# A change to a kernel

A Trainium2 kernel in Tile. Each change is traced through the code before it is run; then its result is given, and at the end why.

## The inputs

From the reference program:

~~~python
D_MODEL = 1024
BATCH = 1
SEQ = 256
DEPTH = 2
CHUNK = 64
N_BRANCH = 3
POOL_GROUPS = 4
POOL_GW = 128
POOL_W = POOL_GROUPS * POOL_GW
POOL_WINDOWS = (2, 4, 8, 16)
ML_HEADS = 4
ML_DH = 128
ML_W = ML_HEADS * ML_DH
CONV_W = 4
FOX_HEADS = 8
FOX_DH = 64
FOX_W = FOX_HEADS * FOX_DH
Q_BLOCK = 128
D_FF = 2816
N_EXPERTS = 8
TOP_K = 2
D_FF_EXPERT = 3584
MOE_BLOCK = 128
NORM_EPS = 1e-6
IN_SIZES = (POOL_W, ML_W, ML_W, ML_W, ML_W, ML_HEADS, ML_HEADS, FOX_W, FOX_W, FOX_W, FOX_HEADS, N_BRANCH * D_MODEL)
IN_W = sum(IN_SIZES)
N_DENSE = (DEPTH + 1) // 2
N_MOE = DEPTH // 2
DEPTH_2 = 1
HEAD_DIM = 64
RWKV_HEADS = 6
RWKV_W = RWKV_HEADS * HEAD_DIM
D_DECAY_LORA = 64
D_AAA_LORA = 64
D_GATE_LORA = 128
RWKV_SPLITS = (RWKV_W, RWKV_W, RWKV_W, D_DECAY_LORA, D_AAA_LORA, D_GATE_LORA)
RWKV_COLS = sum(RWKV_SPLITS)
GN_EPS = 64e-5
NSA_Q_HEADS = 6
NSA_KV_GROUPS = 2
NSA_Q_PER_KV = NSA_Q_HEADS // NSA_KV_GROUPS
NSA_W = NSA_Q_HEADS * HEAD_DIM
NSA_N_BRANCH = 3
CMP_LEN = 32
def setup_inputs(seed=0):
    out = dict(first_inputs(seed))
    for name, value in second_inputs(seed + 1).items():
        if name != "x":
            out[name + "_2"] = value
    return out
def setup_inputs(seed=0):
    import zlib
    import numpy as np
    out = dict(_drawn_inputs(seed))
    spreads = {}
    factors = {'ml_b_i': 64.0,
     'post_mix_norm_2': 3.577,
     'pre_ffn_norm_2': 3.566,
     'post_ffn_norm_2': 18.462,
     'rw_k_k_2': 27.071,
     'rw_k_a_2': 4.239,
     'rw_gn_w_2': 4.492,
     'rw_gn_b_2': 5.612,
     'cmp_pe_k_2': 64.0,
     'cmp_pe_v_2': 8.0,
     's5_lam_re_2': 64.0,
     's5_lam_im_2': 26.096,
     's5_log_dt_2': 27.136,
     's5_b_re_2': 37.088,
     's5_b_im_2': 36.808,
     's5_c_re_2': 35.6,
     's5_c_im_2': 36.2,
     'conv_b_2': 3.63,
     'ple_norm_2': 35.787}
    for name, (base, spread) in spreads.items():
        noise = np.random.default_rng([zlib.crc32(name.encode()), seed]).standard_normal(out[name].shape)
        drawn = base * np.exp(spread * noise) if base else spread * noise
        out[name] = __import__('jax').numpy.asarray(drawn.astype(out[name].dtype))
    for name, factor in factors.items():
        out[name] = (out[name] * factor).astype(out[name].dtype)
    return out
~~~

## The kernel

This version passes the check below. Parts that the changes do not touch are left out, as marked.

~~~python
import math
from contextlib import ExitStack, contextmanager
import numpy as np
import concourse.bass as bass
import concourse.tile as tile
from concourse import mybir
from concourse._compat import with_exitstack
F32 = mybir.dt.float32
F32R = mybir.dt.float32r
I32 = mybir.dt.int32
U32 = mybir.dt.uint32
U8 = mybir.dt.uint8
# ... lines 13 to 15 left out
P = 128
T = 256
D = 1024
EPS = 1e-6
BIG = 1e30
NT1 = 10
NRAW, NHL, NW = 3, 2, 6
MIX_UNITS = (1, 2, 3, 4, 5, 6, 0, 7, 8, 9, 10)
# ... lines 24 to 26 left out
        self.at = {}
        self.parts = []
        self.n = 0
    def add(self, name, a):
        a = np.asarray(a, np.float32)
        a = a.reshape(a.shape[0], -1)
        if a.shape[0] < P:
            a = np.concatenate([a, np.zeros((P - a.shape[0], a.shape[1]), np.float32)], 0)
        self.at[name] = (self.n, a.shape[1])
        self.parts.append(a)
        self.n += a.shape[1]
    def array(self):
        return np.ascontiguousarray(np.concatenate(self.parts, 1))
def cols_of(v):
    return np.asarray(v).reshape(-1, P).T
# ... lines 42 to 50 left out
class Seen:
    def __init__(self, ctx, tc, aps, at):
        self.ctx, self.tc, self.nc, self.aps = ctx, tc, tc.nc, aps
        self.at = at
        self.sets = {}
        self.early = []
        self.n = 0
        nc = self.nc
        e = ctx.enter_context
# ... lines 60 to 66 stand in the diff
        self.constants("c0", self.cst)
        self.ident = self.col("ident")
        self.mhalf = self.cst.tile([P, 16], F32, name="mhalf")
        nc.gpsimd.memset(self.mhalf, -0.5)
    @contextmanager
# ... lines 72 to 86 stand in the diff
        (queue or self.nc.scalar).dma_start(t, a)
        self.sets[name] = t
    def name(self, s):
        self.n += 1
        return f"{s}_{self.n}"
    def col(self, name, rows=slice(0, P)):
        rows = slice(0, rows) if isinstance(rows, int) else rows
        where, o, n = self.at[name]
        return self.sets[where][rows, o : o + n]
    def psA(self, shape):
        return self.ps.tile(shape, F32, tag="A", bufs=self.banks["A"], name=self.name("A"))
    def psB(self, shape):
        return self.ps.tile(shape, F32, tag="B", bufs=self.banks["B"], name=self.name("B"))
    def psN(self, shape):
        return self.ps.tile(shape, F32, tag="N", bufs=self.banks["N"], name=self.name("N"))
    def ahead(self, aps):
        for ap in aps:
            raw = self.slot("raw", 2048, F32)
            self.nc.sync.dma_start(raw, ap)
            self.early.append(raw)
    def unit(self, ap, n=2048, own=False):
        nc = self.nc
        place = self.own_slot if own else self.slot
        if self.early and not own:
            raw = self.early.pop(0)
        else:
            raw = place("raw", n, F32)
# ... lines 114 to 121 stand in the diff
    def own_slot(self, tag, n, dt):
        return self.act.tile([P, n], dt, tag=tag + "+", bufs=self.more[tag], name=self.name(tag))
    def slot(self, tag, n, dt):
        base, more = self.depth[tag][0], self.more.get(tag, 0)
        i = self.depth[tag][1]
        self.depth[tag][1] = (i + 1) % (base + more)
        pool, t, b = (self.ring, tag, base) if i < base else (self.act, tag + "+", more)
        return pool.tile([P, n], dt, tag=t, bufs=b, name=self.name(tag))
# ... lines 130 to 147 left out
        for k, tb in order:
# ... lines 149 to 157 left out
    def rstd(self, ss, n, count, eps):
        nc = self.nc
        r = self.act.tile([P, n], F32, tag=f"rstd{n}", bufs=4, name=self.name("rstd"))
        nc.gpsimd.tensor_scalar(r, ss, 1.0 / count, eps, op0=ALU.mult, op1=ALU.add)
        nc.gpsimd.tensor_tensor(r, r, self.mhalf[:, 0:n], op=ALU.pow)
        return r
    def sumsq(self, out, x, junk):
        nc = self.nc
        nc.vector.scalar_tensor_tensor(junk, x, 1.0, x, op0=ALU.mult, op1=ALU.mult, accum_out=out)
    def meansq(self, out, src):
        j = self.act.tile([P, 512], F32, tag=self.junk[0], bufs=self.junk[1], name=self.name("sqj"))
        for i in range(0, src.shape[-1], 512):
            n = i // 512
            self.nc.scalar.activation(j, src[:, i : i + 512], AF.Square, scale=D**-0.5, accum_out=out[:, n : n + 1])
    def halves(self, tag="msq"):
        t = self.cst.tile([P, 2, 2], F32, tag=tag, bufs=2, name=self.name(tag))
        return t
    def rms(self, m):
        r = self.cst.tile([P, 1], F32, tag="rms", bufs=8, name=self.name("rms"))
        self.nc.vector.tensor_scalar(r, m[:, 0:1], EPS, m[:, 1:2], op0=ALU.add, op1=ALU.add)
        self.nc.gpsimd.tensor_tensor(r, r, self.mhalf[:, 0:1], op=ALU.pow)
        return r
# ... lines 180 to 183 left out
    def make_T(self, src, nk, gain=None, tag="xT", bufs=1):
        hl = self.act.tile([P, 2, nk, T], F32R, tag=tag, bufs=bufs, name=self.name(tag))
        self.fill_T(hl, src, range(nk), gain)
        return hl[:, 0], hl[:, 1]
    def fill_T(self, hl, src, ks, gain=None):
        nc = self.nc
        hi, lo = hl[:, 0], hl[:, 1]
        for k0 in ks[::2]:
            ps = self.psB([P, 2, T])
# ... lines 193 to 195 left out
            if gain is None or isinstance(gain, float):
                g = 1.0 if gain is None else gain
                h, q, l = hi[:, k0 : k0 + 2], ps, lo[:, k0 : k0 + 2]
                nc.scalar.activation(h, q, AF.Copy, scale=g)
                nc.vector.scalar_tensor_tensor(l, q, g, h.bitcast(F32), op0=ALU.mult, op1=ALU.subtract)
            else:
                for k in (k0, k0 + 1):
                    h, q, l = hi[:, k], ps[:, k - k0], lo[:, k]
# ... lines 204 to 217 stand in the diff
        ws = A[f"ws{l}"]
        xs = A[f"xs{l}"]
        br = A[f"br{l}"]
        wo = A[f"wo{l}"]
        def tile_(shape, tag, dt=F32, bufs=1):
            return act.tile(shape, dt, tag=tag, bufs=bufs, name=self.name(tag))
# ... lines 224 to 226 left out
        hT = self.norm_T(x, self.col(f"mix_g{l}"), msq)
# ... lines 228 to 230 left out
        nc.vector.tensor_tensor(wgl, wgs, wgh.bitcast(F32), op=ALU.subtract)
        gp = self.psB([36, T])
        for k in range(8):
            self.mm3(gp, wgh[:, k], wgl[:, k], hT[0][:, k], hT[1][:, k], k == 0, k == 7)
# ... lines 235 to 262 left out
        for tb in range(2):
# ... lines 264 to 275 left out
        for tb in range(2):
            nc.vector.tensor_copy(fv[tb], o[tb])
        selc = tile_([12, 12, P], "selc", F32R)
        for h0, n, v in ((0, 4, 1.0), (4, 8, -8.0)):
            rows = self.ident[0:12, h0 : h0 + n].unsqueeze(2).to_broadcast([12, n, P])
# ... lines 281 to 301 left out
        def rows(i, step, put):
            outs = [self.psA([P, 512]) for _ in range(2)]
            for kh in range(2):
                self.xs_unit(self.unit(xs[i + kh]), hT, 4 * kh, outs, kh == 0, kh == 1)
                if step is not None:
                    next(step, None)
            for tb in range(2):
                put(tb, outs[tb])
        def put_pool(tb, o):
            nc.scalar.copy(pu[tb], o)
        def put_v(tb, o):
            nc.gpsimd.memset(mv[tb][:, :, P : P + 4], 1.0)
            nc.scalar.copy(mv[tb][:, :, 0:P], o.rearrange("p (h d) -> p h d", h=4))
# ... lines 315 to 318 left out
        def gate(i, nb, step=None):
            def put(tb, o):
                g = tile_([P, 512], "gt", bufs=8)
# ... lines 322 to 328 stand in the diff
            if step is not None:
                next(step, None)
            c = slice(nb * 512, nb * 512 + 512)
            for tb in range(2):
                g = gates[i, nb, tb]
                if (nb, tb) not in done[0]:
                    done[0].add((nb, tb))
                    nc.vector.scalar_tensor_tensor(mg[tb][:, c], g, 1.0, o[tb], op0=ALU.add, op1=ALU.mult)
                else:
                    nc.vector.scalar_tensor_tensor(g, g, 1.0, o[tb], op0=ALU.add, op1=ALU.mult)
                    e = nc.vector if last else nc.gpsimd
                    e.tensor_tensor(mg[tb][:, c], mg[tb][:, c], g, op=ALU.add)
# ... lines 341 to 343 left out
        rows(4, fox_steps, put_pool)
# ... lines 345 to 349 left out
        for _ in fox_steps:
# ... lines 351 to 357 left out
        for _ in ml_steps:
# ... lines 359 to 366 left out
        for _ in pool_steps:
# ... lines 368 to 371 left out
        mT = tile_([P, 2, 8, T], "xT", F32R)
# ... lines 373 to 376 left out
        msq = self.halves()
# ... lines 378 to 382 left out
    def fox(self, fqk, fv, Fh, selc, out, tile_):
# ... lines 384 to 403 left out
        def values(h, ps, fsum):
# ... lines 405 to 409 left out
            pT = tile_([P, 3, P], "pT", bufs=2)
# ... lines 411 to 417 left out
        prev = None
        for h in range(8):
# ... lines 420 to 422 left out
            prev = now
# ... lines 424 to 426 left out
    def mlstm(self, mqk, mv, mo, Mh, selc, acol, em, tile_):
# ... lines 428 to 447 left out
        def values(h, pt):
# ... lines 449 to 458 left out
            ss = tile_([P, 2], "m_ss", bufs=2)
# ... lines 460 to 468 left out
        prev = None
        for h in range(4):
# ... lines 471 to 473 left out
            prev = now
# ... lines 475 to 477 left out
    def pooled(self, pu, wgrp, scale, y, tile_):
# ... lines 479 to 493 left out
        prev = None
        for g in range(4):
# ... lines 496 to 498 left out
            prev = now
# ... lines 500 to 502 left out
    def ffn(self, x, msq, beside=iter(())):
        nc = self.nc
        gu, dn = self.aps["ffgu"], self.aps["ffdn"]
        hT = self.norm_T(x, self.col("ffn_g0"), msq)
# ... lines 507 to 527 left out
        msq = self.halves()
        for tb in range(2):
# ... lines 530 to 532 left out
    def split(self, a):
# ... lines 534 to 536 left out
        nc.scalar.copy(ah, a)
        nc.vector.tensor_tensor(al, a, ah.bitcast(F32), op=ALU.subtract)
        return ah, al
    def down(self, ab, w, acc, start, stop):
# ... lines 541 to 544 left out
        for k, tb in order:
            s = slice(tb * P, tb * P + P)
            for cb in range(2):
                c = slice(cb * 512, cb * 512 + 512)
                self.mm3(acc[tb][cb], ah[:, k, s], al[:, k, s], wh[:, k, c], wl[:, k, c], start and k == 0, stop and k == 1)
    def moe(self, x, msq, coming=()):
        nc, act = self.nc, self.act
        gain = self.col("ffn_g1")
        def tile_(shape, tag, dt=F32, bufs=1):
            return act.tile(shape, dt, tag=tag, bufs=bufs, name=self.name(tag))
# ... lines 555 to 561 stand in the diff
        hT = self.make_T(xn, 8, gain)
        xnh = tile_([P, 2, D], "xnh", F32R)
        xnl = tile_([P, 2, D], "xnl", F32R)
        for tb in range(2):
            nc.scalar.copy(xnh[:, tb], xn[tb])
            nc.vector.tensor_tensor(xnl[:, tb], xn[tb], xnh[:, tb].bitcast(F32), op=ALU.subtract)
# ... lines 568 to 570 left out
        nc.vector.tensor_tensor(wrs[:, :, 1], wr, wrs[:, :, 0].bitcast(F32), op=ALU.subtract)
# ... lines 572 to 575 left out
        lp = self.psB([16, T])
        for k in range(8):
            nc.tensor.matmul(lp, wrs[:, k].rearrange("p a e -> p (a e)"), hT[0][:, k], start=k == 0, stop=False)
            nc.tensor.matmul(lp, wrz[:, k].rearrange("p a e -> p (a e)"), hT[1][:, k], start=False, stop=k == 7)
        lT = tile_([16, T], "r_lT")
        nc.scalar.copy(lT, lp)
        ps = self.psB([P, 2, 2, 8])
        for tb in range(2):
# ... lines 584 to 590 left out
        for tb in range(2):
# ... lines 592 to 599 left out
        A = tile_(E2, "rA")
        nc.vector.tensor_tensor(A, o1, o2, op=ALU.add)
        before, ones = self.col("before"), self.col("ones")
        pos = tile_(E2, "pos")
        ps = self.psB(E2)
# ... lines 605 to 607 left out
        nc.vector.scalar_tensor_tensor(pos, ps, 1.0, A, op0=ALU.add, op1=ALU.mult)
# ... lines 609 to 619 left out
        ps = self.psB([P, 8])
        for tb in range(2):
            nc.tensor.matmul(ps, ones[:, 0:P], A[:, tb], start=tb == 0, stop=tb == 1)
        cm = tile_([P, 1], "cm")
        nc.vector.tensor_reduce(cm, ps, axis=AX.X, op=ALU.max)
        cmi = tile_([P, 1], "cmi", I32)
        nc.vector.tensor_copy(cmi, cm)
        iota = self.col("iota")
        W = self.aps["moe"]
        def choose(pcol, first):
            S = tile_([P, 2, P], "S", F32R, bufs=2)
            for tb in range(2):
                nc.vector.tensor_scalar(S[:, tb], iota[:, first : first + P], pcol[tb], None, op0=ALU.is_equal)
            ps = self.psB([P, 2, P])
            for tb in range(2):
                nc.tensor.transpose(ps[:, tb], S[:, tb].bitcast(F32), self.ident)
            ST = tile_([P, 2, P], "ST", F32R, bufs=2)
# ... lines 637 to 643 stand in the diff
                    nc.tensor.matmul(ps, S[:, tb], v[:, tb, c], start=i == 0, stop=i == 3)
                nc.scalar.copy(xr[:, c], ps)
            return xr
        def turn(src, tag, n, gain=None):
            xT = tile_([P, 2, n, P], tag, F32R, bufs=2)
            for k0 in range(0, n, 4):
                ps = self.psB([P, 4, P])
                for k in range(4):
                    nc.tensor.transpose(ps[:, k], src[:, (k0 + k) * P : (k0 + k) * P + P], self.ident)
                if gain is None:
                    q = slice(k0, k0 + 4)
                    nc.scalar.copy(xT[:, 0, q], ps)
                    nc.vector.tensor_tensor(xT[:, 1, q], ps, xT[:, 0, q].bitcast(F32), op=ALU.subtract)
                else:
                    for k in range(4):
                        q, g = k0 + k, gain[:, k0 + k : k0 + k + 1]
                        nc.scalar.activation(xT[:, 0, q], ps[:, k], AF.Copy, scale=g)
                        nc.vector.scalar_tensor_tensor(xT[:, 1, q], ps[:, k], g, xT[:, 0, q].bitcast(F32), op0=ALU.mult, op1=ALU.subtract)
            return xT
        def up(xg, unit, m):
            o = self.psA([P, 512])
            for kh in range(2):
# ... lines 666 to 668 left out
                for k in range(4):
                    q = 4 * kh + k
                    self.mm3(o, xg[:, 0, q], xg[:, 1, q], wh[:, k], wl[:, k], q == 0, q == 7)
# ... lines 672 to 677 left out
        def down(aT, unit, acc, start, stop):
            for kh in range(2):
# ... lines 680 to 682 left out
                for k in range(2):
                    q = 2 * kh + k
# ... lines 685 to 691 stand in the diff
                nc.vector.tensor_tensor(ol[:, c], acc[cb], oh[:, c].bitcast(F32), op=ALU.subtract)
            return oh, ol
        def give(oh, ol, ST, gcol):
            for tb in range(2):
                for c in halves():
                    ps = self.psB([P, 512])
                    nc.tensor.matmul(ps, ST[:, tb], oh[:, c], start=True, stop=False)
# ... lines 699 to 706 left out
        S, ST = chosen(0)
        STs, xg = {0: ST}, {0: turn(gather(S), "xg", 8, gain)}
# ... lines 709 to 711 left out
        for i, (e, c) in enumerate(steps):
            if e + 1 < 8:
                if c == 1:
                    S, STs[e + 1] = chosen(e + 1)
                elif c == 2:
                    xr = gather(S)
                elif c == 3:
                    xg[e + 1] = turn(xr, "xg", 8, gain)
            more = i + 1 < len(steps)
            if more:
                ne, nch = steps[i + 1]
                u = unit_of(ne, nch)
                g = up(xg[ne], u, 0)
# ... lines 725 to 728 left out
            if more:
                a = gated(g, up(xg[ne], u, 1))
            if c == 0:
                acc = [self.psB([P, 512]) for _ in range(2)]
            down(aT, unit_of(e, c), acc, c == 0, c == NCH - 1)
            if c == NCH - 1:
# ... lines 735 to 741 stand in the diff
                pe = tile_([P, 2], "pe")
                ge = tile_([P, 2], "ge")
                nc.vector.tensor_copy(pe, pos[:, :, bass.ds(e, 1)])
                nc.vector.tensor_copy(ge, G[:, :, bass.ds(e, 1)])
                S, ST = choose([pe[:, tb : tb + 1] for tb in range(2)], P)
                xe = turn(gather(S), "xg", 8, gain)
                acc = [self.psB([P, 512]) for _ in range(2)]
                for c in range(NCH):
                    unit = lambda j, c=c: self.unit(W[bass.ds(e * (6 * NCH) + (6 * c + j), 1)].rearrange("u p n -> p (u n)"), own=True)
                    a = gated(up(xe, unit, 0), up(xe, unit, 1))
# ... lines 752 to 773 stand in the diff
        kT = tile_([P, 2, T], "kT")
        uT = tile_([P, 2, T], "uT")
        nc.gpsimd.memset(kc[:, :, 2], 0.0)
        nc.gpsimd.tensor_copy(kc[:, 0, 2, 0:32:2], col("pe_k"))
        nc.gpsimd.tensor_copy(kc[:, 1, 2, 0:32:2], col("pe_v"))
        def project(u):
            ps = self.psA([P, 2, T])
            self.ws_unit(self.unit(ws[u]), hT, ps)
            for fb in range(2):
                b = 2 * u + fb - 2
                z = ps[:, fb]
                if b < 0:
                    nc.scalar.copy(uT[:, b + 2], z)
                elif b < 11:
                    nc.scalar.activation(zs[:, b], z, AF.Copy, scale=omu[:, b : b + 1])
                    nc.vector.scalar_tensor_tensor(zs[:, b, 1:T], z[:, 0 : T - 1], mu[:, b : b + 1], zs[:, b, 1:T], op0=ALU.mult, op1=ALU.add)
                elif b < 14:
                    nc.scalar.copy(qT[:, b - 11], z)
# ... lines 792 to 804 left out
        ps = [self.psA([P, 288]) for _ in range(2)]
        for kh in range(2):
# ... lines 807 to 809 left out
            for k in range(4):
                q = 4 * kh + k
                for tb in range(2):
                    s = slice(tb * P, tb * P + P)
                    self.mm3(ps[tb], hT[0][:, q, s], hT[1][:, q, s], wh[:, k], wl[:, k], q == 0, q == 7)
        for tb in range(2):
            nc.scalar.copy(vw[tb][:, 0:T], ps[tb][:, 0:T])
            nc.scalar.activation(vw[tb][:, T : T + 18], ps[tb][:, T : T + 18], AF.Tanh, scale=0.5)
            nc.vector.tensor_scalar(vw[tb][:, T : T + 18], vw[tb][:, T : T + 18], 0.5, 0.5, op0=ALU.mult, op1=ALU.add)
        s5 = self.s5(uT, tile_, o_all)
        nsa = self.nsa(qT, kc, kT, vw, tile_, o_all)
# ... lines 821 to 824 left out
        for g in (s5, nsa):
            for _ in g:
                pass
        if dump is not None:
# ... lines 829 to 834 stand in the diff
        for kh in (1, 0):
            self.fill_T(mT, o_all, range(4 * kh, 4 * kh + 4))
            for nb in range(2):
                self.xs_unit(self.unit(wo[2 * nb + kh]), (mT[:, 0], mT[:, 1]), 4 * kh, outs[nb], kh == 1, kh == 0)
        return self.add_normed(x, [[outs[cb][tb] for cb in range(2)] for tb in range(2)], "post_mix_g", "kc")
# ... lines 840 to 846 stand in the diff
                self.meansq(ms[:, tb, cb : cb + 1], ps[tb][cb])
        for tb in range(2):
            r = self.rms(ms[:, tb])
            for cb in range(2):
                c = slice(cb * 512, cb * 512 + 512)
                nc.vector.scalar_tensor_tensor(f[tb][:, c], ps[tb][cb], r, g[:, c], op0=ALU.mult, op1=ALU.mult)
                e = nc.vector if cb else nc.gpsimd
                e.tensor_tensor(x[tb][:, c], x[tb][:, c], f[tb][:, c], op=ALU.add)
                self.meansq(msq[:, tb, cb : cb + 1], x[tb][:, c])
        return msq
    def rwkv(self, zs, tile_, o_all):
        nc, col = self.nc, self.col
        N3 = [P, 3, T]
        R, K = zs[:, 0:3], zs[:, 3:6]
        def psR(shape):
            return self.ps.tile(shape, F32, tag="B", bufs=self.banks["B"], name=self.name("B"))
        half = tile_([P, 6], "half")
        nc.vector.tensor_scalar(half, col("w0a0"), 0.5, None, op0=ALU.mult)
        wg = tile_([P, 2 * 384], "lora")
# ... lines 866 to 869 left out
        sq = tile_(N3, "tmpA")
# ... lines 871 to 873 left out
        for tb in range(2):
# ... lines 875 to 881 left out
        ld = tile_(N3, "ld")
# ... lines 883 to 890 left out
        nc.vector.tensor_scalar(ld, ld, 1.0, c0, op0=ALU.add, op1=ALU.mult)
# ... lines 892 to 894 left out
        ps = psR([6, T])
        for tb in range(2):
# ... lines 897 to 904 left out
        for tb in range(2):
# ... lines 906 to 936 left out
        for tb in range(2):
# ... lines 938 to 941 left out
        ep = tile_([P, 6, P], "tmpA")
# ... lines 943 to 973 left out
            Am = tile_([P, 6, 4, P], ("xT", "big")[c])
# ... lines 975 to 1090 left out
    def nsa(self, qT, kc, kT, vw, tile_, o_all):
        nc, col = self.nc, self.col
        w1 = self.aps["cmp_w1"]
        w2 = tile_([P, 192], "cw2")
# ... lines 1095 to 1126 left out
        for tb in range(2):
# ... lines 1128 to 1148 left out
            pT = self.psN([96, 2, P])
            for g in range(2):
                nc.tensor.transpose(pT[:, g], pc[:, 3 * g : 3 * g + 3].rearrange("p h n -> p (h n)"), self.ident)
            pTs = tile_([96, 2, P], "pT", bufs=2)
# ... lines 1153 to 1161 left out
        for tb in range(2):
# ... lines 1163 to 1181 left out
        def values(br, h, ps, fsum):
# ... lines 1183 to 1187 left out
            pT = tile_([P, 3, P], "pT", bufs=2)
# ... lines 1189 to 1203 left out
        prev = None
        for br in range(2):
            for h in range(6):
# ... lines 1207 to 1209 left out
                prev = now
# ... lines 1211 to 1233 left out
    def s5_tables(self):
        def tile_(shape, tag, dt=F32, bufs=1):
            return self.act.tile(shape, dt, tag=tag, bufs=bufs, name=self.name(tag))
# ... lines 1237 to 1243 left out
        col = self.col
# ... lines 1245 to 1251 left out
        mag = self.exp_exact(t0, tile_)
        v.tensor_tensor(th, lim, dt, op=ALU.mult)
        v.tensor_scalar(t0, th, 1.0 / (2 * math.pi), MAGIC, op0=ALU.mult, op1=ALU.add)
        v.tensor_scalar(t0, t0, MAGIC, None, op0=ALU.subtract)
# ... lines 1256 to 1261 left out
        psh, psl = tile_(S8, "s_ph", F32R), tile_(S8, "s_pl")
        v.tensor_copy(psh, psi)
        v.tensor_tensor(psl, psi, psh.bitcast(F32), op=ALU.subtract)
# ... lines 1265 to 1271 stand in the diff
        pos = col("pos").unsqueeze(1).to_broadcast([P, 4, T])
        for h in range(2):
            k = slice(4 * h, 4 * h + 4)
# ... lines 1275 to 1277 left out
            def wrap():
                v.tensor_scalar(qh, fh, MAGIC, None, op0=ALU.add)
                v.tensor_scalar(qh, qh, MAGIC, None, op0=ALU.subtract)
                v.tensor_tensor(fh, fh, qh, op=ALU.subtract)
# ... lines 1282 to 1297 left out
        v.tensor_tensor(cs, cs, mag, op=ALU.mult)
        v.tensor_tensor(sn, sn, mag, op=ALU.mult)
# ... lines 1300 to 1311 left out
        v.tensor_tensor(t1, t1, t2, op=ALU.subtract)
        v.tensor_tensor(fi, t1, t0, op=ALU.mult)
        C8 = [P, 8, 32]
# ... lines 1315 to 1352 stand in the diff
            rot = tile_([P, 2, T], "s_rot", bufs=2)
            nc.sync.dma_start(rot.rearrange("p a t -> p (a t)"), self.parked[:, 2 * T * k : 2 * T * (k + 1)])
            sn, cs = rot[:, 0], rot[:, 1]
# ... lines 1356 to 1358 left out
            w1, w2, g = w_(), w_(), w_()
            csb = cs.unsqueeze(1).to_broadcast([P, 2, T])
            snb = sn.unsqueeze(1).to_broadcast([P, 2, T])
            v.tensor_tensor(w1, ps, csb, op=ALU.mult)
            v.tensor_tensor(w2, ps, snb, op=ALU.mult)
            nc.gpsimd.tensor_tensor(w1[:, 0], w1[:, 0], w2[:, 1], op=ALU.add)
            nc.gpsimd.tensor_tensor(w2[:, 0], w1[:, 1], w2[:, 0], op=ALU.subtract)
            mg = mag[:, k : k + 1].to_broadcast([P, T])
            v.tensor_tensor_scan(g[:, 0], mg, w1[:, 0], 0.0, op0=ALU.mult, op1=ALU.add)
# ... lines 1368 to 1376 stand in the diff
        y, t = w_(), w_()
        for j in range(2):
            v.scalar_tensor_tensor(y[:, j], uT[:, j], col("d_s5")[:, j : j + 1], py[:, j], op0=ALU.mult, op1=ALU.add)
# ... lines 1380 to 1383 left out
        v.scalar_tensor_tensor(yl, y, 0.5, yh.bitcast(F32), op0=ALU.mult, op1=ALU.subtract)
        wh, wl = self.unit(self.aps["glu_2"], 1024)
        wh = wh.rearrange("p (k f) -> p k f", k=2)
        wl = wl.rearrange("p (k f) -> p k f", k=2)
        for tb in range(2):
# ... lines 1389 to 1396 left out
    def conv_ffn(self, x, msq):
        nc, act = self.nc, self.act
        col = self.col
        gu, dn = self.aps["upgu_2"], self.aps["dn_2"]
        hT = self.norm_T(x, col("pre_ffn_g"), msq)
# ... lines 1402 to 1413 left out
        def part(u):
            o = self.psA([P, 2, T])
            self.ws_unit(self.unit(gu[u]), hT, o)
# ... lines 1417 to 1424 left out
        for u in range(nu):
            last = u == nu - 1
            g = None if last else part(2 * u + 2)
            ab = self.split(a)
            if not last:
# ... lines 1430 to 1488 stand in the diff
            self.meansq(msq[:, tb], x[tb])
        return msq
    def run(self, out):
        x = self.load_x(self.aps["x"])
        with self.phase("tm0"):
            msq = self.token_mixing(0, x, self.first_msq(x))
        with self.phase("ffn", None, 3, 1):
            msq = self.ffn(x, msq, self.s5_tables())
# ... lines 1497 to 1509 stand in the diff
            t = self.cst.tile([P, D], F32, name=f"x{tb}")
            self.nc.sync.dma_start(t, ap[tb * P : tb * P + P])
            x.append(t)
        return x
def pack(I):
    I = {k: np.asarray(v) for k, v in I.items()}
    C0, CL, CM, C2, C3, C5, R = (Cols() for _ in range(7))
    A = {}
    C0.add("ident", np.eye(P))
    tt = np.arange(P)
    tri = np.where(tt[None, :] <= tt[:, None], 0.0, -BIG)
    CL.add("maskt", np.concatenate([np.zeros((P, P)), tri], 1))
    triT = np.where(tt[None, :] >= tt[:, None], 0.0, BIG)
    CL.add("maskT", np.concatenate([triT, np.zeros((P, P))], 1))
    C0.add("ones", np.ones((P, T)))
# ... lines 1525 to 1571 left out
    at = {}
# ... lines 1573 to 1576 left out
def pack2(I, A, C0, C2, C3, C5, R):
    C0.add("pre_mix_g", cols_of(I["pre_mix_norm_2"][0]))
    C0.add("pre_ffn_g", cols_of(I["pre_ffn_norm_2"][0]))
    for n, k in (("final_g", "final_norm_g"), ("post_mix_g", "post_mix_norm_2"), ("post_ffn_g", "post_ffn_norm_2"),
                 ("ple_g", "ple_norm_2")):
        R.add(n, I[k].reshape(1, -1))
    R.add("gn", np.concatenate([I["rw_gn_w_2"], I["rw_gn_b_2"]], 1))
    w = I["w_in_2"][0]
    sizes = (("r", 384), ("k", 384), ("v", 384), ("la", 128), ("gl", 128), ("q", 384), ("kc", 128), ("vc", 128), ("ks", 128),
# ... lines 1586 to 1590 left out
    qh = S["q"].reshape(D, 2, 3, 64).transpose(0, 2, 1, 3).reshape(D, 384)
    dup = lambda a: np.concatenate([a[:, 0:64], a[:, 0:64], a[:, 64:], a[:, 64:]], 1)
    cols = [S["s5"], S["r"], S["k"], S["v"], S["la"], S["gl"], qh, dup(S["kc"]), dup(S["vc"]), S["ks"], S["kw"]]
    A["ws_2"] = units_ws(np.concatenate(cols, 1))
# ... lines 1595 to 1604 stand in the diff
        for h in range(2):
            hind[64 * h : 64 * h + 64, b, 2 * b + h] = 1.0
    C2.add("hind", hind)
    C2.add("hindT", hind.transpose(2, 1, 0))
    i = np.arange(P)
    up, upi = i[None] > i[:, None], i[None] >= i[:, None]
    C2.add("mask4", np.concatenate([up, upi], 1))
    C2.add("maskl", up.T)
    lev = []
    for l in range(7):
        m = 1 << l
        lev.append((i[:, None] // (2 * m) == i[None] // (2 * m)) & (i[:, None] // m % 2 == 0) & (i[None] // m % 2 == 1))
    A["lev_2"] = np.stack(lev, 1).astype(np.float32).reshape(P, -1)
    pe = lambda a: a.reshape(16, P).T
    C2.add("pe_k", pe(I["cmp_pe_k_2"][0]))
    C2.add("pe_v", pe(I["cmp_pe_v_2"][0]))
    w1 = lambda a: a.reshape(16, P, P).transpose(1, 0, 2).reshape(P, 2048)
    A["cmp_w1"] = np.stack([w1(I["cmp_w1_k_2"][0]), w1(I["cmp_w1_v_2"][0])])
# ... lines 1623 to 1629 left out
    cm = -slopes[None, :, None] * np.abs(dc)[:, None] + np.where(dc >= 0, 0.0, -BIG)[:, None]
# ... lines 1631 to 1647 left out
    for m, n in enumerate(("re", "im")):
        bm = I["s5_b_" + n + "_2"][0].reshape(2, 4, 2, 64, 16)
        cm = I["s5_c_" + n + "_2"][0].reshape(8, 2, 16, 64)
# ... lines 1651 to 1669 left out
def kernel(**inputs):
# ... lines 1671 to 1673 left out
    A, at = pack(inputs)
    arrays, aps = {}, {}
    for name, a in A.items():
        arrays[f"in_{name}"] = a
        aps[name] = nc.dram_tensor(f"in_{name}", a.shape, mybir.dt.from_np(a.dtype), kind="ExternalInput").ap()
# ... lines 1679 to 1683 left out
~~~

## The check

Each version is built for the chip and then run in the instruction-level simulator with its race detector on. The run must end, and the outputs must be finite and agree with the reference within bounds. A version can fail by a data race, a semaphore race, a deadlock, NaN or inf, wrong values, a read of memory that it has not written, or a refusal by the build. The simulator fills memory that was never written with NaN and refuses most reads of bytes that still belong to an earlier tile. Tile gives a tile its slot at its first write; tiles of one tag take their slots in the order in which the code first writes them, while other ready work may be reordered; a deadlock over slots is found when the kernel is built.

## Change 1, to the kernel above

~~~diff
--- before.py
+++ after.py
@@ -60,7 +60,8 @@
         self.ring = e(tc.tile_pool(name="ring", bufs=1))
         self.cst = e(tc.tile_pool(name="cst", bufs=1))
         dram = e(tc.tile_pool(name="dram", bufs=1, space=bass.MemoryType.DRAM))
-        self.parked = dram.tile([P, 2 * 8 * T + 3 * 8 * 32 + 8], F32, name="parked")
+        self.parked_e = dram.tile([2, P, D], F32, name="parked_e")
+        self.parked = dram.tile([P, 2 * 8 * T + 2 * 8 * 32 + 8], F32, name="parked")
         self.act = None
         self.depth = {"raw": [NRAW, 0], "hi": [NHL, 0], "lo": [NHL, 0]}
         self.more = {}
@@ -72,15 +73,17 @@
     def phase(self, name, consts=None, raw=0, parts=0, banks={"A": 4, "B": 4}, junk=("sqj", 2)):
         psum = self.tc.tile_pool(name=name + "_ps", bufs=1, space=bass.MemoryType.PSUM)
         with self.tc.tile_pool(name=name, bufs=1) as p, psum as self.ps:
-            self.act, self.banks, self.junk = p, banks, junk
+            self.act, self.banks, self.junk, self.count = p, banks, junk, 0
             self.more = {"raw": raw, "hi": parts, "lo": parts}
             for tag, d in self.depth.items():
-                d[1] = len(self.early) % (d[0] + self.more[tag]) if tag == "raw" else 0
+                d[1] = 0
             if consts:
                 self.constants(consts, p)
             yield
         self.act = None
         self.sets.pop(consts, None)
+    def rowbuf(self, tb, dt=F32):
+        return self.cst.tile([P, D], dt, tag=f"xn{tb}", name=self.name("xn"))
     def constants(self, name, pool, queue=None):
         a = self.aps[name]
         t = pool.tile([P, a.shape[1]], F32, name=self.name(name))
@@ -114,8 +117,10 @@
             nc.sync.dma_start(raw, ap)
         hi = place("hi", n, F32R)
         lo = place("lo", n, F32R)
-        for i in range(0, n, 1024):
-            c = slice(i, min(i + 1024, n))
+        step = 512 if self.count < 3 else 1024
+        self.count += 1
+        for i in range(0, n, step):
+            c = slice(i, min(i + step, n))
             nc.scalar.copy(hi[:, c], raw[:, c])
             nc.vector.tensor_tensor(lo[:, c], raw[:, c], hi[:, c].bitcast(F32), op=ALU.subtract)
         return hi, lo
@@ -204,14 +209,36 @@
                     nc.scalar.activation(h, q, AF.Copy, scale=gain[:, k : k + 1])
                     nc.vector.scalar_tensor_tensor(l, q, gain[:, k : k + 1], h.bitcast(F32), op0=ALU.mult, op1=ALU.subtract)
     def norm_T(self, x, gain, msq):
+        return self.scaled_T(x, [self.rms(msq[:, tb]) for tb in range(2)], gain)
+    def scaled_T(self, x, r, gain, inplace=False):
         nc = self.nc
-        xn = [self.act.tile([P, D], F32, tag=f"xn{tb}", name=self.name("xn")) for tb in range(2)]
-        r = [self.rms(msq[:, tb]) for tb in range(2)]
+        xn = x if inplace else [self.rowbuf(tb) for tb in range(2)]
         for cb in range(2):
             c = slice(cb * 512, cb * 512 + 512)
             nc.vector.tensor_scalar(xn[0][:, c], x[0][:, c], r[0], None, op0=ALU.mult)
             nc.scalar.activation(xn[1][:, c], x[1][:, c], AF.Copy, scale=r[1])
         return self.make_T(xn, 8, gain)
+    def two_norms(self, x, g):
+        nc = self.nc
+        xg = [self.rowbuf(tb) for tb in range(2)]
+        ms, mg = self.halves("msf"), self.halves()
+        for tb in range(2):
+            for cb in range(2):
+                c = slice(cb * 512, cb * 512 + 512)
+                nc.vector.tensor_tensor(xg[tb][:, c], x[tb][:, c], g[:, c], op=ALU.mult)
+                self.meansq(mg[:, tb, cb : cb + 1], xg[tb][:, c])
+                self.meansq(ms[:, tb, cb : cb + 1], x[tb][:, c])
+        r1, r12 = [], []
+        for tb in range(2):
+            v, w = (self.cst.tile([P, 1], F32, tag="rms", bufs=8, name=self.name("rms")) for _ in range(2))
+            nc.vector.tensor_scalar(v, ms[:, tb, 0:1], EPS, ms[:, tb, 1:2], op0=ALU.add, op1=ALU.add)
+            nc.vector.tensor_scalar(w, v, EPS, mg[:, tb, 0:1], op0=ALU.mult, op1=ALU.add)
+            nc.vector.tensor_tensor(w, w, mg[:, tb, 1:2], op=ALU.add)
+            nc.gpsimd.tensor_tensor(w, w, self.mhalf[:, 0:1], op=ALU.pow)
+            nc.gpsimd.tensor_tensor(v, v, self.mhalf[:, 0:1], op=ALU.pow)
+            r1.append(v)
+            r12.append(w)
+        return xg, r1, r12
     def token_mixing(self, l, x, msq):
         nc, act = self.nc, self.act
         A = self.aps
@@ -322,7 +349,7 @@
                 nc.scalar.activation(g, o, AF.Tanh, scale=0.5)
                 gates[i, nb, tb] = g
             rows(8 + 4 * i + 2 * nb, step, put)
-        mg = [tile_([P, D], f"xn{tb}") for tb in range(2)]
+        mg = [self.rowbuf(tb) for tb in range(2)]
         done = [set(), set()]
         def branch(i, nb, y, step=None, last=False):
             o = self.xs_block([br[2 * i + nb]], y)
@@ -555,7 +582,7 @@
         def halves():
             return [slice(cb * 512, cb * 512 + 512) for cb in range(2)]
         r = [self.rms(msq[:, tb]) for tb in range(2)]
-        xn = [tile_([P, D], f"xn{tb}") for tb in range(2)]
+        xn = [self.rowbuf(tb) for tb in range(2)]
         for c in halves():
             nc.vector.tensor_scalar(xn[0][:, c], x[0][:, c], r[0], None, op0=ALU.mult)
             nc.scalar.activation(xn[1][:, c], x[1][:, c], AF.Copy, scale=r[1])
@@ -637,7 +664,7 @@
             nc.scalar.copy(ST, ps)
             return S, ST
         def gather(S):
-            xr = tile_([P, D], "xn0")
+            xr = self.rowbuf(0)
             for c in halves():
                 ps = self.psB([P, 512])
                 for i, (tb, v) in enumerate(((0, xnh), (0, xnl), (1, xnh), (1, xnl))):
@@ -685,7 +712,7 @@
                     for cb, c in enumerate(halves()):
                         self.mm3(acc[cb], aT[:, 0, q], aT[:, 1, q], wh[:, k, c], wl[:, k, c], start and q == 0, stop and q == 3)
         def take(acc):
-            oh = tile_([P, D], "xn1", F32R)
+            oh = self.rowbuf(1, F32R)
             ol = tile_([P, D], "bgain", F32R)
             for cb, c in enumerate(halves()):
                 nc.scalar.copy(oh[:, c], acc[cb])
@@ -735,7 +762,8 @@
                 out = (*take(acc), STs[e], [G[:, tb, e : e + 1] for tb in range(2)])
         give(*out)
         self.ahead(coming)
-        final = self.bcast("final_g", D, "xT")
+        final = self.slot("raw", D, F32)
+        self.row_to(final, "final_g")
         over = nc.values_load(cmi[0:1, 0:1], min_val=0, max_val=T)
         with self.tc.If(over > P):
             with self.tc.For_i(0, 8, 1) as e:
@@ -752,22 +780,24 @@
                     down(turn(a, "aT", 4), unit, acc, c == 0, c == NCH - 1)
                 give(*take(acc), ST, [ge[:, tb : tb + 1] for tb in range(2)])
         return final
+    def row_to(self, t, name):
+        _, o, m = self.at[name]
+        self.nc.scalar.dma_start(t, self.aps["rows"][:, o : o + m].partition_broadcast(P))
     def bcast(self, name, n, tag=None):
         _, o, m = self.at[name]
         t = self.act.tile([P, n], F32, tag=tag or ("b_" + name), name=self.name("b_" + name))
         self.nc.scalar.dma_start(t, self.aps["rows"][:, o : o + n].partition_broadcast(P))
         return t
-    def second_mix(self, x, msq, dump=None):
+    def second_mix(self, x, hT, dump=None):
         nc, act = self.nc, self.act
         ws, xs = self.aps["ws_2"], self.aps["xs_2"]
         def tile_(shape, tag, dt=F32, bufs=1):
             return act.tile(shape, dt, tag=tag, bufs=bufs, name=self.name(tag))
         col = self.col
-        hT = self.norm_T(x, col("pre_mix_g"), msq)
-        o_all = [tile_([P, D], f"xn{tb}") for tb in range(2)]
+        o_all = [self.rowbuf(tb) for tb in range(2)]
         mu = col("mu")
         omu = tile_([P, 11], "omu")
-        nc.vector.tensor_scalar(omu, mu, -1.0, 1.0, op0=ALU.mult, op1=ALU.add)
+        nc.gpsimd.tensor_scalar(omu, mu, -1.0, 1.0, op0=ALU.mult, op1=ALU.add)
         zs = tile_([P, 11, T], "zs")
         qT = tile_([P, 3, T], "qT")
         kc = tile_([P, 2, 3, T], "kc")
@@ -829,6 +859,7 @@
             for tb in range(2):
                 nc.sync.dma_start(dump[tb * P : tb * P + P], o_all[tb])
             return
+        self.embed(tile_)
         mT = tile_([P, 2, 8, T], "xT", F32R)
         wo = self.aps["wo_2"]
         outs = [[bank([P, 512]) for _ in range(2)] for bank in (self.psA, self.psN)]
@@ -840,7 +871,7 @@
     def add_normed(self, x, ps, gain, tag="bgain"):
         nc = self.nc
         g = self.bcast(gain, D, tag)
-        f = [self.act.tile([P, D], F32, tag=f"xn{tb}", name=self.name("f")) for tb in range(2)]
+        f = [self.rowbuf(tb) for tb in range(2)]
         ms, msq = self.halves("msf"), self.halves()
         for tb in range(2):
             for cb in range(2):
@@ -1265,7 +1296,7 @@
         park = tile_([P, self.parked.shape[1]], "park")
         NT = 2 * 8 * T
         tab = park[:, 0:NT].rearrange("p (k a t) -> p k a t", k=8, a=2)
-        nc.gpsimd.tensor_copy(park[:, NT + 768 : NT + 776], mag)
+        nc.gpsimd.tensor_copy(park[:, NT + 512 : NT + 520], mag)
         f, q = tab[:, :, 1], tab[:, :, 0]
         yield
         hp = col("half_pi")
@@ -1315,38 +1346,34 @@
         cr = col("c_re").rearrange("p (k c) -> p k c", k=8)
         ci = col("c_im").rearrange("p (k c) -> p k c", k=8)
         frb, fib = fr.unsqueeze(2).to_broadcast(C8), fi.unsqueeze(2).to_broadcast(C8)
-        co = park[:, NT : NT + 768].rearrange("p (i k c) -> p i k c", i=3, k=8)
-        co = [co[:, i] for i in range(3)]
+        co = park[:, NT : NT + 512].rearrange("p (i k c) -> p i k c", i=2, k=8)
+        co = [co[:, i] for i in range(2)]
         yield
         v.tensor_tensor(co[0], cr, frb, op=ALU.mult)
         v.tensor_tensor(co[1], ci, fib, op=ALU.mult)
         v.tensor_tensor(co[0], co[0], co[1], op=ALU.subtract)
-        v.tensor_scalar(co[1], co[0], -1.0, None, op0=ALU.mult)
-        v.tensor_tensor(co[2], cr, fib, op=ALU.mult)
         w = tile_(C8, "s_w")
         v.tensor_tensor(w, ci, frb, op=ALU.mult)
-        v.scalar_tensor_tensor(co[2], co[2], -1.0, w, op0=ALU.mult, op1=ALU.subtract)
+        v.tensor_tensor(co[1], cr, fib, op=ALU.mult)
+        v.scalar_tensor_tensor(co[1], co[1], -1.0, w, op0=ALU.mult, op1=ALU.subtract)
         yield
         nc.gpsimd.dma_start(self.parked, park)
     def s5(self, uT, tile_, o_all):
         nc, col = self.nc, self.col
         v = nc.vector
         NT = 2 * 8 * T
-        cm = tile_([P, 776], "s_cm")
+        cm = tile_([P, 520], "s_cm")
         nc.sync.dma_start(cm, self.parked[:, NT:])
-        co = cm[:, 0:768].rearrange("p (i k c) -> p i k c", i=3, k=8)
-        co = [co[:, i] for i in range(3)]
-        mag = cm[:, 768:776]
+        co = cm[:, 0:512].rearrange("p (i k c) -> p i k c", i=2, k=8)
+        mag = cm[:, 512:520]
         def w_(dt=F32, shape=[P, 2, T]):
             return tile_(shape, "w", dt, NW)
         bb = col("b_s5").rearrange("p (m j s) -> p m j s", m=2, j=2)
         py = self.psN([P, 2, T])
-        def put(k, w1, w2):
+        def put(k, w1):
             o = py[32 * (k % 4) : 32 * (k % 4) + 32, k // 4]
-            nc.tensor.matmul(o, co[0][:, k], w1[:, 0], start=True, stop=False)
-            nc.tensor.matmul(o, co[1][:, k], w2[:, 1], start=False, stop=False)
-            nc.tensor.matmul(o, co[2][:, k], w2[:, 0], start=False, stop=False)
-            nc.tensor.matmul(o, co[2][:, k], w1[:, 1], start=False, stop=True)
+            nc.tensor.matmul(o, co[:, 0, k], w1[:, 0], start=True, stop=False)
+            nc.tensor.matmul(o, co[:, 1, k], w1[:, 1], start=False, stop=True)
         prev = None
         for k in range(8):
             j, r = k // 4, slice(32 * (k % 4), 32 * (k % 4) + 32)
@@ -1368,9 +1395,11 @@
             v.tensor_tensor_scan(g[:, 1], mg, w2[:, 0], 0.0, op0=ALU.mult, op1=ALU.add)
             v.tensor_tensor(w1, g, csb, op=ALU.mult)
             v.tensor_tensor(w2, g, snb, op=ALU.mult)
+            nc.gpsimd.tensor_tensor(w1[:, 0], w1[:, 0], w2[:, 1], op=ALU.subtract)
+            nc.gpsimd.tensor_tensor(w1[:, 1], w1[:, 1], w2[:, 0], op=ALU.add)
             if prev:
                 put(*prev)
-            prev = k, w1, w2
+            prev = k, w1
             yield
         put(*prev)
         yield
@@ -1430,59 +1459,52 @@
                 a = gated(u + 1, g, part(2 * u + 3))
             self.down(ab, self.unit(dn[u]), acc, u == 0, last)
         self.add_normed(x, acc, "post_ffn_g")
-    def embed(self):
-        nc, act = self.nc, self.act
-        pT = act.tile([P, 2, T], F32, tag="pT", name=self.name("pT"))
-        nc.scalar.dma_start(pT, self.aps["p_2"])
-        ph = act.tile([P, 2, T], F32R, tag="ph", name=self.name("ph"))
-        pl = act.tile([P, 2, T], F32R, tag="pl", name=self.name("pl"))
+    def embed(self, tile_):
+        nc = self.nc
+        pT = tile_([P, 2, T], "s_rot", bufs=2)
+        nc.sync.dma_start(pT, self.aps["p_2"])
+        ph, pl = tile_([P, 2, T], "ld", F32R), tile_([P, 2, T], "tmpA", F32R)
         nc.scalar.copy(ph, pT)
-        nc.vector.tensor_tensor(pl, pT, ph.bitcast(F32), op=ALU.subtract)
+        nc.gpsimd.tensor_tensor(pl, pT, ph.bitcast(F32), op=ALU.subtract)
         wh, wl = self.unit(self.aps["ple_2"][0])
         wh = wh.rearrange("p (k f) -> p k f", k=2)
         wl = wl.rearrange("p (k f) -> p k f", k=2)
-        e = [act.tile([P, D], F32, tag=f"e{tb}", name=self.name("e")) for tb in range(2)]
-        ss = act.tile([P, 2], F32, tag="nss", bufs=2, name=self.name("nss"))
-        j = act.tile([P, D], F32, tag="fj", name=self.name("fj"))
-        g = self.bcast("ple_g", D, "bgain")
+        ms = self.halves("mse")
         for tb in range(2):
             s = slice(tb * P, tb * P + P)
+            e = tile_([P, D], "kc")
             for cb in range(2):
                 c = slice(cb * 512, cb * 512 + 512)
-                ps = self.psA([P, 512])
+                ps = self.psB([P, 512])
                 for k in range(2):
                     self.mm3(ps, ph[:, k, s], pl[:, k, s], wh[:, k, c], wl[:, k, c], k == 0, k == 1)
-                nc.scalar.copy(e[tb][:, c], ps)
-            self.sumsq(ss[:, tb : tb + 1], e[tb], j)
-        r = self.rstd(ss, 2, D, EPS)
-        for tb in range(2):
-            nc.vector.scalar_tensor_tensor(e[tb], e[tb], r[:, tb : tb + 1], g, op0=ALU.mult, op1=ALU.mult)
-        return e
-    def finish(self, x, e, out):
+                nc.scalar.copy(e[:, c], ps)
+                self.meansq(ms[:, tb, cb : cb + 1], e[:, c])
+            nc.gpsimd.tensor_scalar(e, e, self.rms(ms[:, tb]), 1.0, op0=ALU.mult, op1=ALU.mult)
+            nc.gpsimd.dma_start(self.parked_e[tb], e)
+    def finish(self, x, out):
         nc, act = self.nc, self.act
+        e = []
+        g = self.bcast("ple_g", D, "ple_g")
+        for tb in range(2):
+            t = act.tile([P, D], F32, tag=f"e{tb}", name=self.name("e"))
+            nc.sync.dma_start(t, self.parked_e[tb])
+            nc.gpsimd.tensor_scalar(t, t, 0.5, 1.0, op0=ALU.mult, op1=ALU.mult)
+            nc.gpsimd.tensor_tensor(t, t, g, op=ALU.mult)
+            e.append(t)
         xT = self.make_T(x, 8)
         wg = self.aps["pleg_2"]
+        for tb in range(2):
+            nc.gpsimd.tensor_tensor(x[tb], x[tb], e[tb], op=ALU.add)
         for nb in range(2):
             o = self.xs_block([wg[2 * nb], wg[2 * nb + 1]], xT)
             c = slice(nb * 512, nb * 512 + 512)
             for tb in range(2):
                 t = act.tile([P, 512], F32, tag="ft", bufs=2, name=self.name("ft"))
                 nc.scalar.activation(t, o[tb], AF.Tanh, scale=0.5)
-                nc.vector.tensor_scalar(t, t, 0.5, 0.5, op0=ALU.mult, op1=ALU.add)
                 nc.vector.tensor_tensor(t, t, e[tb][:, c], op=ALU.mult)
                 nc.vector.tensor_tensor(t, t, x[tb][:, c], op=ALU.add)
                 nc.sync.dma_start(out[tb * P : tb * P + P, c], t)
-    def final_norm(self, x, g):
-        nc = self.nc
-        ms, msq = self.halves("msf"), self.halves()
-        for tb in range(2):
-            self.meansq(ms[:, tb], x[tb])
-            r = self.rms(ms[:, tb])
-            for cb in range(2):
-                c = slice(cb * 512, cb * 512 + 512)
-                nc.vector.scalar_tensor_tensor(x[tb][:, c], x[tb][:, c], r, g[:, c], op0=ALU.mult, op1=ALU.mult)
-                self.meansq(msq[:, tb, cb : cb + 1], x[tb][:, c])
-        return msq
     def first_msq(self, x):
         msq = self.halves()
         for tb in range(2):
@@ -1497,13 +1519,16 @@
         with self.phase("tm1"):
             msq = self.token_mixing(1, x, msq)
         with self.phase("moe", "cM", 5, 1):
-            msq = self.final_norm(x, self.moe(x, msq, [self.aps["ws_2"][u] for u in MIX_UNITS[0:NRAW]]))
+            g = self.moe(x, msq, [self.aps["ws_2"][u] for u in MIX_UNITS[0 : NRAW - 1]])
+            norms = self.two_norms(x, g)
         with self.phase("mix", "c2", banks=MIX_BANKS, junk=("w", NW)):
-            msq = self.second_mix(x, msq)
+            hT = self.scaled_T(norms[0], norms[2], self.col("pre_mix_g"), True)
+            for tb in range(2):
+                self.nc.vector.scalar_tensor_tensor(x[tb], x[tb], norms[1][tb], g, op0=ALU.mult, op1=ALU.mult)
+            msq = self.second_mix(x, hT)
         with self.phase("cffn", "c3", 3, 1):
-            e = self.embed()
             self.conv_ffn(x, msq)
-            self.finish(x, e, out)
+            self.finish(x, out)
     def load_x(self, ap):
         x = []
         for tb in range(2):
@@ -1595,10 +1620,10 @@
     vg = np.concatenate([S["vs"], S["vw"], S["g"], np.zeros((D, 14), np.float32)], 1)
     A["xs_2"] = vg.reshape(2, 4, P, 288).transpose(0, 2, 1, 3).reshape(2, P, -1)
     A["wo_2"] = units_xs(I["w_out_2"][0])
-    C2.add("mu", cols_of(I["shift_mu_2"][0]))
-    C2.add("w0a0", np.concatenate([cols_of(I["rw_w0_2"][0]), cols_of(I["rw_a0_2"][0])], 1))
+    C0.add("mu", cols_of(I["shift_mu_2"][0]))
+    C0.add("w0a0", np.concatenate([cols_of(I["rw_w0_2"][0]), cols_of(I["rw_a0_2"][0])], 1))
     for n, k in (("k_k", "rw_k_k_2"), ("k_a", "rw_k_a_2"), ("r_k", "rw_r_k_2")):
-        C2.add(n, cols_of(I[k][0]))
+        C0.add(n, cols_of(I[k][0]))
     A["lora"] = np.concatenate([np.concatenate([I["rw_w2_2"][0], I["rw_a2_2"][0]], 0), I["rw_g2_2"][0]], 1)
     hind = np.zeros((P, 3, 6))
     for b in range(3):
~~~

### Trace

1. Hunks in order.
- `parked_e` [2,P,D] is added in DRAM, and `parked` shrinks by 256 columns.
- `phase` resets the ring index to 0 and adds `count`. `rowbuf` puts xn0/xn1 in `cst`.
- `unit` splits in 512 steps for a phase's first three calls.
- `scaled_T` and `two_norms` are new. `mg`, `xn`, `gather`, `take`, `o_all` and `f` use `rowbuf`.
- `final_g` moves to a raw slot, and `row_to` is new.
- `second_mix` takes hT, moves `omu` to gpsimd and calls `embed`.
- S5 tables keep two coefficient planes, and `put` drops to two matmuls after two gpsimd combines.
- `embed` moves into mix on tags s_rot, ld, tmpA and kc. `finish` reloads e.
- `final_norm` goes, `ahead` takes 2 units, and five constants move from C2 to C0.

2. Does `final` outlive the moe pool? In moe the raw cycle is 3+5 = 8. Each expert chunk is six units (`6 * NCH`), and 3584/512 gives NCH 7, so 8·7·6 = 336 units, and 336 mod 8 = 0. `ahead` takes i = 0 and 1, then `final` takes i = 2. The test `i < base` with base 3 puts all three in `self.ring`. The overflow loop uses `own=True`, so it does not move the index or touch the ring.

3. Does resetting `d[1] = 0` with two early tiles misplace a ring tile? In mix `more` is 0, so every index 0, 1, 2 picks `(self.ring, "raw", 3)`. First writes run ahead0, ahead1, final, then the third mix unit. A later unit takes `final`'s slot, whose last readers are the `x[tb]` updates before `second_mix`. Those updates wait on no later unit, so no cycle arises. `MIX_UNITS[0:2]` matches the first two pops, provided the unseen project loop keeps its order.

4. The split loop: n = 2048 with step 512 gives 0, 512, 1024, 1536. For n = 1152 (4·288) `min(i + step, n)` ends at 1152. `count` is set in `phase` before any unit. All columns are written.

5. Is the fused norm the same function? With v = mean(x²)+EPS, the first result is x·g·v^-½. Its mean square is mean((xg)²)/v, so the product of both scales is (mean((xg)²) + EPS·v)^-½. The code has `tensor_scalar(w, v, EPS, mg[:, tb, 0:1]...)`, then adds the second half, then pow. w is read from v before v's own pow. `meansq` on each 512 half uses `D**-0.5`, so the two halves sum to the mean. The formulas agree.

6. Lifetimes over the phase edge: xg is in `cst`, r1 and r12 take four of eight rms buffers, and g is in the ring. In mix `scaled_T(..., True)` scales xg in place and `make_T` turns it. Then x becomes x·r1·g, which reads the raw x, not xg. o_all comes next on xn0/xn1 and is written after the transposes release xg. The old xn0 (xr) and xn1 (oh, F32R) tiles end in `gather` and `give` before xg is first written. x is read by `two_norms` only after the conditional loop's `give`, so overflow tokens are included.

7. Does `rowbuf` collide anywhere? In token mixing the norm's xn is consumed by `make_T` before mg is written. In mix, o_all is last read by `fill_T` and `f` follows in `add_normed`; `embed` takes no rowbuf. Per-phase pools lose what `cst` gains (8 KiB), and C0 grows by the moved columns only. If an unseen line still names an xn tag, that is not shown.

8. S5 tables: `co[1]` holds ci·fi, is subtracted from co[0], and is then overwritten with cr·fi, finally −cr·fi − ci·fr. That is the former co[2]. The old sum was co0·w1₀ − co0·w2₁ + co2·(w2₀ + w1₁). The new combines make w1₀−w2₁ and w1₁+w2₀, so it is equal. The column counts: NT = 4096, 512 coefficients, mag at 4608..4615, total 4616. `parked` has 2·8·256 + 512 + 8 = 4616, `cm` is 520 wide and `mag = cm[:, 512:520]`. For k = 0, 3 and 7, `co[:, 0, k]` is 32 columns, as the output's 32 partitions need. Each group starts and stops in one quadrant and column block. py's two T-wide halves share a bank, but one group finishes before the next matmul group begins, so start clears nothing that is still accumulating.

9. The w tag: each k takes w1, w2 and g of six; prev now holds only w1, so pressure falls. The combines are tracked on gpsimd; Pool program order alone is no barrier between Q7 cores, but these two touch different halves of w1 and w2, and the matmul wait is generated.

10. `embed` in mix: it comes after the loops draining s5 and nsa. pT on s_rot is [P,2,T], the tag's own shape. ld and tmpA hold 768 columns against 512 needed. kc holds 2·3·256 = 1536 columns against 1024. Order on kc is kc, e0, e1, then g from `add_normed`. e1 waits for e0's store, and that store waits only on its own chain, so this ends. `psB` tiles are one bank each, freed by the copy. mT and outs come after. If rwkv's drain is in the unseen lines, the tags still resolve through their last accessors.

11. Operand rules: is a gpsimd operand in PSUM anywhere? pl reads pT and ph, e is SBUF, and the finish adds are SBUF. None touches PSUM. `pl` is written as F32R by gpsimd; the Trainium skill does not say anything against that, so some doubt stays over the builder's rule. The tensor_scalar with a [P,1] pointer then 1.0 on gpsimd is likewise a form not shown elsewhere. The gpsimd DMA has equal types, so it is no cast.

12. `finish`: `parked_e[tb]` is written by gpsimd DMA in mix and read by sync DMA in cffn. The Trainium skill says DMAs need the first one's completion semaphore; the access is on one DRAM tile, and Tile records that dependence. Values: e·½·g, x + that, then tanh·(e/2) + x. The old form was x + e·(½tanh+½), which is equal. `make_T(x, 8)` precedes the in-place add to x, so the gate sees the old x, and the write-after-read is tracked.

13. Constants: `mu`, `w0a0`, `k_k`, `k_a` and `r_k` are added to C0 in `pack2`, where `pre_mix_g` already goes, so C0 is joined after that. `col` looks up `where` by name, and c0 is loaded at construction. `second_mix` reads `mu` and `rwkv` the other four, with the same names.

14. Weighing: no printed line yields a fault. The riskiest new access is `final` and the early units crossing the pool edge, closed by `i < base` with 336 mod 8 = 0. What remains is builder doubt over gpsimd forms and unseen xn users. The forecast is a pass.

Verdict before the run: it passes the check (chance of passing: 86 in 100).

### Result

The version passed the check.

## Why change 1 passed

A near version deadlocked:

~~~text
DeadlockException: Deadlock detected!
Tile xn_2612_15658 (needed by I-15660, InstTensorScalarPtr from kernel.py::218) is waiting for a slot of tag 'xn0' of pool 'cst' (bufs=1); all of that tag's slots are held by xn_2595_15610.
Tile xn_2613_15659 (needed by I-15661, InstActivation from kernel.py::219) is waiting for a slot of tag 'xn1' of pool 'cst' (bufs=1); all of that tag's slots are held by xn_2596_15611.
Tile hi_2635_15844 (needed by I-15846, InstTensorCopy from kernel.py::124) is waiting for a slot of tag 'hi' of pool 'ring' (bufs=2); all of that tag's slots are held by hi_2628_15716, hi_2631_15779.
[cut]
~~~

From that version to this one:

~~~diff
--- before.py
+++ after.py
@@ -211,7 +211,7 @@
     def norm_T(self, x, gain, msq):
         return self.scaled_T(x, [self.rms(msq[:, tb]) for tb in range(2)], gain)
-    def scaled_T(self, x, r, gain):
+    def scaled_T(self, x, r, gain, inplace=False):
         nc = self.nc
-        xn = [self.rowbuf(tb) for tb in range(2)]
+        xn = x if inplace else [self.rowbuf(tb) for tb in range(2)]
         for cb in range(2):
             c = slice(cb * 512, cb * 512 + 512)
@@ -1523,5 +1523,5 @@
             norms = self.two_norms(x, g)
         with self.phase("mix", "c2", banks=MIX_BANKS, junk=("w", NW)):
-            hT = self.scaled_T(norms[0], norms[2], self.col("pre_mix_g"))
+            hT = self.scaled_T(norms[0], norms[2], self.col("pre_mix_g"), True)
             for tb in range(2):
                 self.nc.vector.scalar_tensor_tensor(x[tb], x[tb], norms[1][tb], g, op0=ALU.mult, op1=ALU.mult)
~~~

The easiest place to break is the hand-over of `xg` from `two_norms` to `scaled_T`. `rowbuf` gives every tile the tags `xn0` and `xn1` in pool `cst`, and the message prints `bufs=1` for `xn0`. `norms[0]` is still in both slots when `scaled_T` starts, because its `x[0]` and `x[1]` are exactly those tiles.

The line that keeps this right is `xn = x if inplace else [self.rowbuf(tb) for tb in range(2)]`, called with `True`. Source and destination are then one tile, so no slot is asked for. `o_all` asks for the slots only later, once the transposes in `make_T` can finish with `xg`.

The near version always took new row buffers. The first write of the new `xn0`, I-15660 (InstTensorScalarPtr), also reads the old `xn0`. It needs the slot that the old tile can release only after that same read. I-15661 (InstActivation) does the same on `xn1`. The `hi` wait in the ring is likely a consequence: without `hT`, the matmuls that release the split weights cannot run.

The rule is that a tile gets its slot at its first write, and the slot is free only after the holder's last access. The first half comes from the checker's description; the message shows the old tiles still holding the slots. The near version produced no program.

On a chip. No chip run of this version is shown, and a pass in the simulator leaves that open.

The trace in hindsight. The forecast was right. Step 6 decided it: "scales xg in place and `make_T` turns it", with o_all on xn0/xn1 only afterwards. It did not say that a fresh row buffer there would wait on its own source, and step 14 ranked the raw ring as the riskiest place instead, so the real risk was closed only in part.

Step 6 has one slip that does not change its conclusion: the old `xr` ends in `turn`, whose transposes read what `gather` returns, not in `gather`. 

The result settles the doubts of steps 11 and 14: the builder accepts the gpsimd write of `pl` as F32R and the gpsimd `tensor_scalar` with a [P,1] pointer, and no unseen xn user breaks the build. Step 3 rested on the left-out order of the project loop, step 7 on unseen xn lines, and step 10 on the left-out drain of rwkv.

To carry over. When a change moves tiles into a shared tag with one slot and keeps one alive across a call, check whether the callee's first write to a new tile of that tag reads the tile still holding the slot; working in place avoids that self-wait here.
